# A change to a kernel

A Trainium2 kernel in Tile. Each change is traced through the code before it is run; then its result is given, and at the end why.

## The inputs

From the reference program:

~~~python
D_MODEL = 1024
BATCH = 1
SEQ = 512
DEPTH = 2
N_EVEN = (DEPTH + 1) // 2
N_ODD = DEPTH // 2
RET_HEADS = 4
RET_DK = 128
RET_DV = 256
RET_CHUNK = 128
ROPE_BASE = 10000.0
RET_QK = RET_HEADS * RET_DK
RET_V = RET_HEADS * RET_DV
SSM_HEADS = 16
SSM_HEADDIM = 64
SSM_DINNER = SSM_HEADS * SSM_HEADDIM
SSM_STATE = 128
SSM_GROUPS = 2
SSM_CONV = 4
SSM_CHUNK = 128
SSM_XBC = SSM_DINNER + 2 * SSM_GROUPS * SSM_STATE
EVEN_SPLITS = [RET_QK, RET_QK, RET_V, RET_V, SSM_DINNER, SSM_XBC, SSM_HEADS]
EVEN_IN = sum(EVEN_SPLITS)
EVEN_MIX = RET_V + SSM_DINNER
CONF_DIM = D_MODEL // 2
CONF_KERNEL = 31
S5_DIM = D_MODEL // 2
S5_GROUP = 16
S5_GROUPS = S5_DIM // S5_GROUP
S5_STATE = 64
ODD_IN = 2 * CONF_DIM + S5_DIM
ODD_MIX = CONF_DIM + S5_DIM
D_FF = 2816
FFN_CONV = 3
EPS = 1e-6
kernel_name = "hybrid_retention_ssd_conformer_s5_trunk"
F32 = jnp.float32
_first_inputs = setup_inputs
_narrow_inputs = setup_inputs
~~~

The reference program's inputs, by name, type and shape:

~~~text
x: float32 [1, 512, 1024]
mix_norm: float32 [2, 1024]
e_w_in: float32 [1, 1024, 5648]
e_conv_w: float32 [1, 4, 1536]
e_conv_b: float32 [1, 1536]
e_dt_bias: float32 [1, 16]
e_a_log: float32 [1, 16]
e_d: float32 [1, 16]
e_ssm_norm: float32 [1, 1024]
e_w_out: float32 [1, 2048, 1024]
o_w_in: float32 [1, 1024, 1536]
o_dw_w: float32 [1, 31, 512]
o_dw_b: float32 [1, 512]
o_ln_g: float32 [1, 512]
o_ln_b: float32 [1, 512]
o_a_re: float32 [1, 32, 64]
o_a_im: float32 [1, 32, 64]
o_b_re: float32 [1, 32, 64, 16]
o_b_im: float32 [1, 32, 64, 16]
o_c_re: float32 [1, 32, 16, 64]
o_c_im: float32 [1, 32, 16, 64]
o_d: float32 [1, 512]
o_log_step: float32 [1, 32]
o_glu_w: float32 [1, 512, 512]
o_w_out: float32 [1, 1024, 1024]
ffn_norm: float32 [2, 1024]
ffn_w_up: float32 [2, 1024, 5632]
ffn_dw_w: float32 [2, 3, 5632]
ffn_dw_b: float32 [2, 5632]
ffn_w_down: float32 [2, 2816, 1024]
final_norm: float32 [1024]
~~~

## The kernel

This version passes the check below. Parts that the changes do not touch are left out, as marked.

~~~python
import math
from contextlib import nullcontext
import numpy as np
import concourse.bass as bass
import concourse.tile as tile
from concourse import mybir
F32 = mybir.dt.float32
F32R = mybir.dt.float32r
I32 = mybir.dt.int32
AF = mybir.ActivationFunctionType
ALU = mybir.AluOpType
P = 128
T = 512
NT = T // P
D = 1024
KC = D // P
DFF = 2816
NFF = DFF // P
EPS = 1e-6
RH = 4
SH = 16
NPAIR = SH // 2
POOLTAPS = {0: range(1, 31)}
PECONV = (2, 3)
# ... lines 25 to 30 left out
class Trunk:
    def __init__(self, ctx, tc, ins):
# ... lines 33 to 35 left out
        pool = lambda name, bufs, **kw: ctx.enter_context(tc.tile_pool(name=name, bufs=bufs, **kw))
# ... lines 37 to 48 left out
        self.onec = self.const.tile([P, 1], F32, name="onec")
        nc.vector.memset(self.onec, 1.0)
        nc.scalar.activation(self.small("warm", [P, 1], 1), self.onec, AF.Square)
        self.x = [self.xp.tile([P, T], F32, name=f"x{c}") for c in range(KC)]
    def unpack(self, name, items, eng):
        t = self.const.tile([P, sum(n for _, n in items)], F32, name=name)
        eng.dma_start(t, self.ins[name])
        at = 0
        for k, n in items:
            self.c[k] = t[:, at:at + n]
            at += n
    def pp(self, name):
        return self.psum.tile([P, T], F32, name=name, tag="pp", bufs=4)
    def ps(self, name):
        return self.psum.tile([P, T], F32, name=name, tag="ps", bufs=4)
    def tmp(self, name, n=T, dt=F32):
        return self.tp.tile([P, n], dt, name=name, tag="tmp", bufs=6)
    def slot(self, name, dt=F32):
        return self.sl.tile([P, T], dt, name=name, tag="slot", bufs=56)
    def small(self, name, shape, bufs=2, dt=F32):
        return self.sm.tile(shape, dt, name=name, tag=name, bufs=bufs)
    def wload(self, ap, n, eng=None):
        nc = self.nc
        raw = self.wp.tile([P, 1024], F32, name="wraw", tag="wraw", bufs=4)
        hi = self.wp.tile([P, 1024], F32R, name="whi", tag="whi", bufs=3)
        lo = self.wp.tile([P, 1024], F32R, name="wlo", tag="wlo", bufs=3)
        nc.sync.dma_start(raw[:, :n], ap)
        nc.scalar.copy(hi[:, :n], raw[:, :n])
        (eng or nc.vector).tensor_tensor(lo[:, :n], raw[:, :n], hi[:, :n].bitcast(F32), op=ALU.subtract)
        return hi, lo
    def split(self, src, hi, lo):
        self.nc.scalar.copy(hi, src)
        return self.nc.vector.tensor_tensor(lo, src, hi.bitcast(F32), op=ALU.subtract)
    def mm3(self, out, w, x, start, stop):
        mm = self.nc.tensor.matmul
        mm(out, lhsT=w[0], rhs=x[0], start=start, stop=False)
        mm(out, lhsT=w[0], rhs=x[1], start=False, stop=False)
        self.mark = mm(out, lhsT=w[1], rhs=x[0], start=False, stop=stop)
    def proj(self, out, ap, xs, start=True, stop=True, w=None, eng=None):
        nk = len(xs)
        hi, lo = w or self.wload(ap, nk * P, eng)
        for k in range(nk):
            s = slice(k * P, (k + 1) * P)
            self.mm3(out, (hi[:, s], lo[:, s]), xs[k], start and k == 0, stop and k == nk - 1)
    def rsqrt(self, v, shape, name):
        nc = self.nc
        y = self.small(name + "_y", shape)
        b = self.small(name + "_b", shape)
        i = self.small(name + "_i", shape, dt=I32)
        nc.vector.tensor_scalar(i, v.bitcast(I32), 1, None, op0=ALU.arith_shift_right)
        nc.vector.tensor_scalar(y.bitcast(I32), i, -1.0, float(0x5F3759DF), op0=ALU.mult, op1=ALU.add)
        for _ in range(3):
            nc.vector.tensor_tensor(b, y, y, op=ALU.mult)
            nc.vector.scalar_tensor_tensor(b, b, -0.5, v, op0=ALU.mult, op1=ALU.mult)
            nc.vector.scalar_tensor_tensor(y, b, 1.5, y, op0=ALU.add, op1=ALU.mult)
        return y
    def stat_add(self, st, src):
        nc = self.nc
        if "acc" not in st:
            st["acc"] = self.tmp("acc")
            nc.scalar.activation(st["acc"], src, AF.Square)
        else:
            sq = self.tmp("sq")
            nc.scalar.activation(sq, src, AF.Square)
            nc.vector.tensor_tensor(st["acc"], st["acc"], sq, op=ALU.add)
    def rstd_cols(self, acc, n, name):
        nc = self.nc
        p = self.ps("pstat")
        for t in range(NT):
            nc.tensor.matmul(p[:, t:t + 1], lhsT=acc[:, t * P:(t + 1) * P], rhs=self.onec, start=True, stop=True)
        v = self.small(name + "_v", [P, NT])
        nc.vector.tensor_scalar(v, p[:, :NT], 1.0 / n, EPS, op0=ALU.mult, op1=ALU.add)
        return self.rsqrt(v, [P, NT], name)
    def rows(self, col):
        nc = self.nc
        p = self.ps("prow")
        for t in range(NT):
            nc.tensor.transpose(p[:, t * P:(t + 1) * P], col[:, t:t + 1].to_broadcast([P, P]), self.ident)
        r = self.tp.tile([P, T], F32, name="R", tag="R", bufs=2)
        nc.vector.tensor_copy(r, p)
        return r
    def norm_begin(self, gname):
        return dict(g=self.c["g_" + gname], h=[None] * KC)
    def norm_chunk(self, st, c, stat=True):
        nc = self.nc
        x = self.x[c]
        hi = self.slot("xh", F32R)
        lo = self.slot("xl", F32R)
        g = st["g"][:, c:c + 1]
        nc.scalar.activation(hi, x, AF.Copy, scale=g)
        nc.vector.scalar_tensor_tensor(lo, x, g, hi.bitcast(F32), op0=ALU.mult, op1=ALU.subtract)
        st["h"][c] = (hi, lo)
        if stat:
            self.stat_add(st, x)
    def norm_end(self, st):
        st["col"] = self.rstd_cols(st["acc"], D, "rs")
        st["R"] = self.rows(st["col"])
    def ffn(self, l, st, nxt, aside=None, out=None):
# ... lines 147 to 174 left out
        nst = self.norm_begin(nxt)
        spans = [slice(k, min(k + 8, NFF)) for k in range(0, NFF, 8)]
        wdn = lambda c, s: ins[f"wdn{l}"][c, :, s.start * P:s.stop * P]
        for c in range(KC if out is None else KC - 1):
            p = self.pp("pdn")
# ... lines 180 to 184 left out
            else:
                self.stat_add(nst, self.x[c])
                self.gain(nst, c, slice(0, T))
        if out is None:
            return nst
        c = KC - 1
        w = [self.wload(wdn(c, s), (s.stop - s.start) * P) for s in spans]
        HT = T // 2
        for t in range(2):
            ts = slice(t * HT, (t + 1) * HT)
            p = self.pp("pdn")[:, :HT]
            for i, s in enumerate(spans):
# ... lines 197 to 202 left out
    def gain(self, st, c, ts):
        self.nc.gpsimd.tensor_scalar(self.x[c][:, ts], self.x[c][:, ts], st["g"][:, c:c + 1], 1.0, op0=ALU.mult,
                                     op1=ALU.mult)
    def finish(self, st, half, out):
        nc = self.nc
        ts = slice(half * T // 2, (half + 1) * T // 2)
        last = self.tmp("sq")[:, :T // 2]
        nc.scalar.activation(last, self.x[KC - 1][:, ts], AF.Square)
        self.gain(st, KC - 1, ts)
        if half == 0:
            st["p"] = self.ps("pstat")
            for t in range(NT):
                nc.tensor.matmul(st["p"][:, t:t + 1], lhsT=st["acc"][:, t * P:(t + 1) * P], rhs=self.onec, start=True,
                                 stop=True)
        p = st["p"][:, 2 * half:]
        for t in range(2):
            mark = nc.tensor.matmul(p[:, NT + t:NT + t + 1], lhsT=last[:, t * P:(t + 1) * P], rhs=self.onec, start=True,
                                    stop=True)
        v = self.small("fin_v", [P, 2])
        nc.vector.tensor_scalar(v, p[:, :2], 1.0 / D, EPS, op0=ALU.mult, op1=ALU.add)
        nc.vector.scalar_tensor_tensor(v, p[:, NT:NT + 2], 1.0 / D, v, op0=ALU.mult, op1=ALU.add)
        rs = self.rsqrt(v, [P, 2], "fin")
        for t in range(2):
            row = slice((2 * half + t) * P, (2 * half + t + 1) * P)
            for i in range(2):
                p = self.ps("pfin") if i else self.pp("pfin")
                with self.tc.issue_after(mark.ins):
                    for c in range(4):
# ... lines 231 to 237 left out
    def load_params(self):
        self.unpack("c2", PACK2, self.nc.gpsimd)
        self.dw = [self.c[f"dw{l}"].rearrange("p (j k) -> p j k", k=3) for l in range(2)]
        self.db = [self.c[f"db{l}"] for l in range(2)]
    def load_x(self):
# ... lines 243 to 245 left out
        for c in range(KC):
            nc.sync.dma_start(self.x[c], self.ins["xT"][c])
            self.norm_chunk(st, c, False)
            if c in WV0:
                n = min([k for k in (*WV0, KC) if k > c]) - c
# ... lines 251 to 256 left out
    def even(self, st):
        nc = self.nc
        ins = self.ins
        C = self.c
        tri, cb, dtb, alog, dsk, snw = [C[k] for k in ("tri", "cb", "dtb", "alog", "dsk", "snw")]
        cw = C["cw"].rearrange("p (j k) -> p j k", k=4)
        ones = self.const.tile([P, P], F32, name="ones")
        nc.vector.memset(ones, 1.0)
        xs = st["h"]
        def cproj(j, w=None):
            p = self.pp("pxbc")
            self.proj(p, ins["wxbc"][j], xs, w=w)
            return p
        mm = nc.tensor.matmul
        pv = [self.ps("pv0") for _ in range(NT)]
        for k in range(KC):
            hi, lo = st["w"][k]
            for t in range(NT):
                xh, xl = [x[:, t * P:(t + 1) * P] for x in xs[k]]
                o = pv[t][:, :272]
                mm(o, lhsT=xh, rhs=hi, start=k == 0, stop=False)
                mm(o, lhsT=xh, rhs=lo, start=False, stop=False)
                mm(o, lhsT=xl, rhs=hi, start=False, stop=k == KC - 1)
        CH = [P, NT, SH]
        sm = lambda n: self.small(n, CH, bufs=1)
        xd, e, z, z2, q, dt, dA, acs, dec, cdl = [sm("dt" + str(i)) for i in range(10)]
        v0 = [(self.slot("vh", F32R), self.slot("vl", F32R)) for _ in range(2)]
        for t in range(NT):
            self.split(pv[t][:, :256], *[v[:, 256 * (t % 2):256 * (t % 2) + 256] for v in v0[t // 2]])
            nc.scalar.copy(xd[:, t, :], pv[t][:, 256:272])
        first = [cproj(8), cproj(10)]
        for c in range(KC):
            self.stat_add(st, self.x[c])
        self.norm_end(st)
        R, col = st["R"], st["col"]
        bc = lambda t: t.unsqueeze(1).to_broadcast(CH)
        for t in range(NT):
            nc.vector.scalar_tensor_tensor(xd[:, t, :], xd[:, t, :], col[:, t:t + 1], dtb, op0=ALU.mult, op1=ALU.add)
# ... lines 295 to 306 left out
        ea = self.const.tile([P, SH], F32, name="ea")
        nc.scalar.activation(ea, alog, AF.Exp)
        nc.vector.scalar_tensor_tensor(dA, dt, -1.0, bc(ea), op0=ALU.mult, op1=ALU.mult)
        flat = lambda t: t.rearrange("p c h -> p (c h)")
        p = self.ps("pacs")
        nc.tensor.matmul(p[:, 0:64], lhsT=tri, rhs=flat(dA), start=True, stop=True)
        nc.tensor.matmul(p[:, 64:128], lhsT=ones, rhs=flat(dA), start=True, stop=True)
        nc.vector.tensor_copy(flat(acs), p[:, 0:64])
        nc.vector.tensor_tensor(flat(dec), p[:, 64:128], flat(acs), op=ALU.subtract)
        nc.scalar.activation(dec, dec, AF.Exp)
        nc.scalar.activation(flat(cdl), p[:, 64:128], AF.Exp)
        p = self.ps("pacsT")
        for c in range(NT):
            nc.tensor.matmul(p[:SH, c * P:(c + 1) * P], lhsT=dA[:, c, :], rhs=tri, start=True, stop=True)
        acsT = self.tmp("acsT")
        nc.scalar.copy(acsT[:SH], p[:SH])
        acd = self.dram.tile([SH, T], F32, name="acd")
        self.dma_mark = nc.gpsimd.dma_start(acd, acsT[:SH])
# ... lines 325 to 339 left out
        def group(g):
            pre = first if g == 0 else [None, None]
            Bt, Ct[g] = conv(8 + g, "BT", pre[0]), conv(10 + g, "CT", pre[1])
            p = self.ps("pcb")
            for c in range(NT):
                s = slice(c * P, (c + 1) * P)
                nc.tensor.matmul(p[:, s], lhsT=Bt[:, s], rhs=Ct[g][:, s], start=True, stop=True)
            m = self.slot("cbm")
            nc.vector.tensor_tensor(m.rearrange("p (c i) -> p c i", i=P), p.rearrange("p (c i) -> p c i", i=P),
                                    tri.unsqueeze(1).to_broadcast([P, NT, P]), op=ALU.mult)
            cbm[g] = m
            p = self.ps("pBk")
            for c in range(NT - 1):
                s = slice(c * P, (c + 1) * P)
                nc.tensor.transpose(p[:, s], Bt[:, s], self.ident)
            b = self.slot("Bk")
            nc.scalar.copy(b[:, :384], p[:, :384])
            Bk[g] = b
        mix = [None] * 16
        def pair(pr, grp):
# ... lines 360 to 369 left out
            E = self.slot("E")
# ... lines 371 to 373 left out
            for h in range(2):
                for c in range(NT):
                    s = slice(c * P, (c + 1) * P)
                    nc.vector.tensor_scalar(ar[h][:, s], ar[h][:, s], acs[:, c, 2 * pr + h:2 * pr + h + 1], 0.0,
                                            op0=ALU.subtract, op1=ALU.min)
                nc.scalar.activation(ar[h], ar[h], AF.Exp)
                nc.vector.tensor_tensor(ar[h], ar[h], cbm[g], op=ALU.mult)
            p = self.ps("pX")
            for c in range(NT):
                s = slice(c * P, (c + 1) * P)
                nc.tensor.transpose(p[:, s], xc[:, s], self.ident)
            X = self.slot("X")
            v4 = lambda t: t.rearrange("p (c h q) -> p c h q", h=2, q=64)
            hb = lambda t, n: t[:, :n, 2 * pr:2 * pr + 2].unsqueeze(3).to_broadcast([P, n, 2, 64])
            nc.vector.tensor_tensor(v4(X), v4(p), hb(dt, NT), op=ALU.mult)
            XD = self.slot("XD")
            nc.vector.tensor_tensor(v4(XD[:, :384]), v4(X[:, :384]), hb(dec, NT - 1), op=ALU.mult)
            p = self.ps("pst")
            for c in range(NT - 1):
                s = slice(c * P, (c + 1) * P)
                nc.tensor.matmul(p[:, s], lhsT=Bk[g][:, s], rhs=XD[:, s], start=True, stop=True)
            pv = self.slot("prev")
            nc.scalar.copy(pv[:, 0:P], p[:, 0:P])
            for c in range(1, NT - 1):
                for h in range(2):
                    a0, a1 = (c - 1) * P + h * 64, c * P + h * 64
                    nc.vector.scalar_tensor_tensor(pv[:, a1:a1 + 64], pv[:, a0:a0 + 64],
                                                   cdl[:, c, 2 * pr + h:2 * pr + h + 1], p[:, a1:a1 + 64],
                                                   op0=ALU.mult, op1=ALU.add)
            po = self.ps("pyo")
            for c in range(1, NT):
                s = slice(c * P, (c + 1) * P)
                nc.tensor.matmul(po[:, s], lhsT=pv[:, (c - 1) * P:c * P], rhs=Ct[g][:, s], start=True, stop=True)
            pd = self.ps("pyd")
            for h in range(2):
                for c in range(NT):
                    s = slice(c * P, (c + 1) * P)
                    nc.tensor.matmul(pd[64 * h:64 * h + 64, s], lhsT=X[:, c * P + 64 * h:c * P + 64 * h + 64],
                                     rhs=ar[h][:, s], start=True, stop=True)
            y = self.slot("y")
            nc.vector.scalar_tensor_tensor(y, xc, dsk[:, pr:pr + 1], pd, op0=ALU.mult, op1=ALU.add)
# ... lines 415 to 419 left out
        def group_norm(g, grp, ys):
            Rg = self.rows(self.rstd_cols(grp["acc"], 512, "gn"))
            for i in range(4):
                pr = 4 * g + i
                y = ys[i]
                nc.vector.scalar_tensor_tensor(y, y, snw[:, pr:pr + 1], Rg, op0=ALU.mult, op1=ALU.mult)
                hi, lo = self.slot("mh", F32R), self.slot("ml", F32R)
                self.split(y, hi, lo)
                mix[8 + pr] = (hi, lo)
# ... lines 429 to 434 left out
        def rot(ap, name):
            p = self.pp("pqk")
            self.proj(p, ap, xs)
            o = self.slot(name)
            t2 = self.tmp("rot")
            nc.scalar.copy(t2[0:64], p[64:128])
            nc.scalar.copy(t2[64:128], p[0:64])
            nc.vector.tensor_tensor(o, p, cosR, op=ALU.mult)
            nc.vector.tensor_tensor(t2, t2, sinR, op=ALU.mult)
            nc.vector.tensor_tensor(o, o, t2, op=ALU.add)
            return o
        def values(h):
            pv = [self.pp("pv") for _ in range(2)]
            wv = [self.wload(ins["wv"][h - 1, half], 1024) for half in range(2)]
            for t in range(NT):
                o = pv[t // 2][:, 256 * (t % 2):256 * (t % 2) + 256]
                ts = slice(t * P, (t + 1) * P)
                for kc in range(KC):
                    hi, lo = wv[kc // 4]
                    s = slice((kc % 4) * 256, (kc % 4) * 256 + 256)
                    mm(o, lhsT=xs[kc][0][:, ts], rhs=hi[:, s], start=kc == 0, stop=False)
                    mm(o, lhsT=xs[kc][0][:, ts], rhs=lo[:, s], start=False, stop=False)
                    mm(o, lhsT=xs[kc][1][:, ts], rhs=hi[:, s], start=False, stop=kc == KC - 1)
            v = [(self.slot("vh", F32R), self.slot("vl", F32R)) for _ in range(2)]
            for i in range(2):
                self.split(pv[i], *v[i])
            return v
        def head(h):
# ... lines 463 to 467 left out
            for a in range(NT):
                n = T - a * P
                p = self.ps("psc")
                nc.tensor.matmul(p[:, :n], lhsT=k[:, a * P:(a + 1) * P], rhs=q[:, a * P:], start=True, stop=True)
                s = self.tmp("sT")
                nc.vector.scalar_tensor_tensor(s[:, :n], p[:, :n], col[:, a:a + 1], tab[:, :n], op0=ALU.mult,
# ... lines 474 to 479 left out
            for f in range(2):
# ... lines 481 to 485 left out
                gs.append(g)
            py = [self.ps("py") for _ in range(2)]
            bs = self.small("bs", [P, NT, 6])
            mv = self.small("mv", [P, NT, 2])
# ... lines 490 to 502 left out
            for b in range(NT):
                s = slice(256 * (b % 2), 256 * (b % 2) + 256)
                nc.scalar.activation(yn[b // 2][:, s], py[b // 2][:, s], AF.Identity, scale=rs[:, b:b + 1],
                                     bias=nm[:, b:b + 1])
            for f in range(2):
                p = self.ps("pyT")
                for b in range(NT):
                    c0 = 256 * (b % 2) + f * P
# ... lines 511 to 515 left out
        def outp(k0, c, last=None):
            p = self.pp("po")
            self.proj(p, ins["weo"][c, :, k0 * P:(k0 + 4) * P], mix[k0:k0 + 4])
            add = nc.vector.tensor_tensor(self.x[c], self.x[c], p, op=ALU.add)
            if last is not None:
                self.norm_chunk(last, c)
            return add
# ... lines 523 to 526 left out
        def run(*prs):
            for pr in prs:
                ys[pr // 4].append(pair(pr, grp[pr // 4]))
        def outs(k0, half, last=None):
            for c in range(4 * half, 4 * half + 4):
                self.add_mark = outp(k0, c, last)
# ... lines 533 to 556 left out
    def s5_prep(self):
# ... lines 558 to 563 left out
        def sm(shape=S16):
            n_[0] += 1
            return self.s5p.tile(shape, F32, name=f"s5_{n_[0]}")
        def ld(name, shape):
            t = sm(shape)
            nc.gpsimd.dma_start(t, ins[name])
            return t
        with self.tc.issue_after(self.dma_mark.ins), self.tc.issue_after(self.add_mark.ins):
            lr, li, ls = ld("s5ar", S16), ld("s5ai", S16), ld("s5ls", S16)
            half = lambda: [t for s_ in [self.slot("s5m")] for t in
                            (s_[:, :256].rearrange("p (a c) -> p a c", c=16),
                             s_[:, 256:].rearrange("p (a c) -> p a c", c=16))]
            (br, bi), (cr, ci), (bbr, bbi), (bt, nci) = half(), half(), half(), half()
            for t_, n in ((br, "s5br"), (bi, "s5bi"), (cr, "s5cr"), (ci, "s5ci")):
                nc.gpsimd.dma_start(t_, ins[n])
            step, x, th, k, m1, m8, s, c, si, co = [sm() for _ in range(10)]
            magic = 12582912.0
            t, t2_, xc, kk = [sm() for _ in range(4)]
            ki = self.s5p.tile(S16, I32, name="s5ki")
# ... lines 583 to 595 left out
            dv = nc.vector.tensor_tensor
            pexp(step, ls)
            dv(x, lr, step, op=ALU.mult)
            pexp(m1, x)
            dv(m8, m1, m1, op=ALU.mult)
            dv(m8, m8, m8, op=ALU.mult)
            dv(m8, m8, m8, op=ALU.mult)
            dv(th, li, step, op=ALU.mult)
            nc.vector.tensor_scalar(k, th, 1.0 / (2 * math.pi), magic, op0=ALU.mult, op1=ALU.add)
            nc.vector.tensor_scalar(k, k, -magic, None, op0=ALU.add)
# ... lines 606 to 628 left out
            dv(t, e, li, op=ALU.mult)
            dv(fi, fi, t, op=ALU.subtract)
            dv(fi, fi, den, op=ALU.mult)
            nc.vector.tensor_scalar(nci, ci, -1.0, None, op0=ALU.mult)
# ... lines 633 to 639 left out
            def cmul(o_r, o_i, ar, ai, xr, xi, t):
                tt(o_r, ar, xr, op=ALU.mult)
                tt(t, ai, xi, op=ALU.mult)
                tt(o_r, o_r, t, op=ALU.subtract)
                tt(o_i, ar, xi, op=ALU.mult)
                tt(t, ai, xr, op=ALU.mult)
                tt(o_i, o_i, t, op=ALU.add)
            eng.memset(pr[:, :, 0], 1.0)
            eng.memset(pi[:, :, 0], 0.0)
            for m in (1, 2, 4):
                b = lambda t: t[:, :, m:m + 1].to_broadcast([P, 16, m])
                d, r = slice(m + 1, 2 * m + 1), slice(1, m + 1)
                cmul(pr[:, :, d], pi[:, :, d], pr[:, :, r], pi[:, :, r], b(pr), b(pi), pt[:, :, 0:m])
            S256 = [P, 16, 16]
            b = lambda t: t.unsqueeze(2).to_broadcast(S256)
            cmul(bbr, bbi, b(fr), b(fi), br, bi, bt)
            pw2_ = self.slot("s5p2")
# ... lines 657 to 662 left out
            self.w1d = self.dram.tile([2, 4, P, T], F32, name="w1d")
            self.w2d = self.dram.tile([2, 64, 8, T], F32, name="w2d")
            self.tpd = self.dram.tile([P, 8, 8, 64], F32, name="tpd")
            self.rotd = self.dram.tile([3, 2, P, T], F32, name="rotd")
# ... lines 667 to 680 left out
        W = {}
        def rot(h):
            a, b_, c_, d_ = [self.slot(n) for n in ("rotc", "rots", "rott", "rho")]
            v = lambda t: t.rearrange("p (a k) -> p a k", k=64)
            hs = slice(8 * h, 8 * h + 8)
            eng.memset(v(a)[:, :, 0], 1.0)
            eng.memset(v(b_)[:, :, 0], 0.0)
            for n in range(6):
                m = 1 << n
                bc = lambda t: t[:, hs].unsqueeze(2).to_broadcast([P, 8, m])
                d, r = slice(m, 2 * m), slice(0, m)
                cmul(v(a)[:, :, d], v(b_)[:, :, d], v(a)[:, :, r], v(b_)[:, :, r], bc(rots[n][0]), bc(rots[n][1]),
                     v(c_)[:, :, r])
# ... lines 694 to 697 left out
        def weights(q):
            qs = slice(4 * q, 4 * q + 4)
            sh = [P, 4, 8, 16]
            v = lambda t: t.rearrange("p (a j c) -> p a j c", a=4, j=8)
            pw = lambda t: t[:, qs, :].unsqueeze(3).to_broadcast(sh)
            mt = lambda t: t[:, qs, :].unsqueeze(2).to_broadcast(sh)
            w1r, w1i, w2r, w2i, t1, t2 = [self.slot(n) for n in ("w1r", "w1i", "w2r", "w2i", "s5t", "s5u")]
            cmul(v(w1r), v(w1i), pw(qr), pw(qi), mt(bbr), mt(bbi), v(t1))
            V = nc.vector.tensor_tensor
            V(v(w2r), pw(wr), mt(cr), op=ALU.mult)
            V(v(t2), pw(wi), mt(nci), op=ALU.mult)
            V(w2r, w2r, t2, op=ALU.add)
            V(v(w2i), pw(wr), mt(nci), op=ALU.mult)
            V(v(t2), pw(wi), mt(cr), op=ALU.mult)
            V(w2i, w2i, t2, op=ALU.subtract)
            W[q] = (w1r, w1i, w2r, w2i, t1, t2)
        def store(q):
            w1r, w1i, w2r, w2i, t1, t2 = W.pop(q)
            for ri, w in enumerate((w2r, w2i)):
                for g2 in range(2):
                    dma(self.w2d[ri].rearrange("n b (a g x) -> n (b a) g x", a=2, g=2)[:, 4 * q:4 * q + 4, g2, :],
                        w[64 * g2:64 * g2 + 64].rearrange("n (a x) -> n a x", a=4))
            for ri, (w, o) in enumerate(((w1r, t1), (w1i, t2))):
                p = self.ps("pw1")
                for i in range(4):
                    s = slice(i * P, (i + 1) * P)
                    nc.tensor.transpose(p[:, s], w[:, s], self.ident)
                nc.scalar.copy(o, p)
                dma(self.w1d[ri, q], o)
            p = self.ps("pG")
            for a in range(4):
                o = p[:, a * 32:a * 32 + 32]
                c = slice((4 * q + a) * 32, (4 * q + a) * 32 + 32)
                nc.tensor.matmul(o, lhsT=w1r[:, a * P:(a + 1) * P], rhs=cdr[:, c], start=True, stop=False)
                nc.tensor.matmul(o, lhsT=w1i[:, a * P:(a + 1) * P], rhs=cdi[:, c], start=False, stop=True)
            nc.vector.tensor_tensor(gt[:, q * P:(q + 1) * P], gt[:, q * P:(q + 1) * P], p[:, :P], op=ALU.add)
        def toep():
            for i in range(8):
                n = P - 16 * i
                dma(self.tpd[0:n, :, i, :], gt[16 * i:, :].rearrange("p (b x) -> p b x", b=8))
                if i:
                    dma(self.tpd[n:, :, i, :], zt[n:, :].rearrange("p (b x) -> p b x", b=8))
        nop = lambda q: None
        for f, q in ((weights, 0), (weights, 1), (nop, 0), (store, 0), (weights, 2), (store, 1), (weights, 3), (store, 2),
                     (rot, 0), (store, 3), (rot, 1), (nop, 0)):
            f(q)
            yield
        toep()
    def odd(self, st):
        nc = self.nc
        ins = self.ins
        xs = st["h"]
        kb, lg, lb = [self.c[k] for k in ("kb", "lg", "lb")]
        kw = self.c["kw"].rearrange("p (i k) -> p i k", k=31)
        mm = nc.tensor.matmul
        V = nc.vector.tensor_tensor
        cin, cv = [None] * 4, [None] * 4
        def glu_in(i):
            pa = self.pp("pca")
            self.proj(pa, ins["wca"][i], xs)
            pg = self.pp("pcg")
            self.proj(pg, ins["wcg"][i], xs)
            if "R" not in st:
                self.norm_end(st)
            R = st["R"]
            if i in PECONV:
                a = self.tmp("ca")
            else:
                a = self.tp.tile([P, T], F32, name="cp", tag="cp", bufs=2) if i in POOLTAPS else self.slot("ca")
            b = self.tmp("cg")
            V(a, pa, R, op=ALU.mult)
            V(b, pg, R, op=ALU.mult)
            nc.scalar.activation(b, b, AF.Sigmoid)
            if i in PECONV:
                x2 = [self.slot("cx") for _ in range(2)]
                for g in range(2):
                    own, oth = slice(64 * g, 64 * g + 64), slice(64 - 64 * g, 128 - 64 * g)
                    V(x2[g][own], a[own], b[own], op=ALU.mult)
                    nc.vector.memset(x2[g][oth, 0:1], 0.0)
                    nc.scalar.copy(x2[g][oth, 1:], x2[g][own, :T - 1])
                cin[i] = x2
                return
            V(a, a, b, op=ALU.mult)
            cin[i] = a
            o = self.slot(f"cv{i}")
            nc.scalar.activation(o, a, AF.Identity, scale=kw[:, i, 30:31], bias=kb[:, i:i + 1])
            cv[i] = o
            pa = o
            if i in POOLTAPS and len(POOLTAPS[i]) < 30:
                pa = self.slot("cvp")
                nc.gpsimd.memset(pa, 0.0)
            for s in POOLTAPS.get(i, ()):
                t = self.tp.tile([P, T], F32, name="prod", tag="prod", bufs=1)
                nc.gpsimd.tensor_scalar(t, a, kw[:, i, 30 - s:31 - s], 1.0, op0=ALU.mult, op1=ALU.mult)
                nc.gpsimd.tensor_tensor(pa[:, s:], pa[:, s:], t[:, :T - s], op=ALU.add)
            cvp[i] = pa
        cvp = {}
        def conv(i, shifts=range(1, 31), after=None):
            a = cv[i]
            shifts = [s for s in shifts if s not in POOLTAPS.get(i, ())]
            for n, s in enumerate(shifts):
                with self.tc.issue_after(after.ins) if after and not n else nullcontext():
                    nc.vector.scalar_tensor_tensor(a[:, s:], cin[i][:, :T - s], kw[:, i, 30 - s:31 - s], a[:, s:],
                                                   op0=ALU.mult, op1=ALU.add)
        def conv_loads(i):
            for h in range(4):
                t = self.slot("kd")
                ld(t, ins["kd"][PECONV.index(i), :, h * T:(h + 1) * T])
                kd.setdefault(i, []).append(t)
        def conv_pe(i):
            p = self.ps("pcv")
            for j in range(16):
                s = 2 * j
                for g in range(2):
                    w = kd[i][j // 4][:, (j % 4) * P + 64 * g:(j % 4) * P + 64 * g + 64]
                    mm(p[64 * g:64 * g + 64, s:], lhsT=w, rhs=cin[i][g][:, :T - s], start=j == 0, stop=j == 15)
            cv[i] = cvp[i] = self.slot(f"cv{i}")
            nc.scalar.activation(cv[i], p, AF.Identity, bias=kb[:, i:i + 1])
        us, sst, kd = {}, {}, {}
        def s5_state(q):
            p = self.pp("pu")
            self.proj(p, ins["wu"][q], xs)
            if "R" not in st:
                self.norm_end(st)
            uf = self.slot("uf")
            V(uf, p, st["R"], op=ALU.mult)
            u2 = [self.slot("u2")[:64].rearrange("p (g x) -> p g x", g=4) for _ in range(2)]
            for b in range(2):
                p = self.ps("pu2")
                for j in range(4):
                    nc.tensor.transpose(p[:64, j * P:(j + 1) * P], uf[:, 4 * b + j::8], self.ident)
                for e in range(2):
                    nc.scalar.copy(u2[e].rearrange("p g (j c) -> p j g c", c=16)[:, 4 * b:4 * b + 4],
                                   p[:64].rearrange("p (j g c) -> p j g c", j=4, g=8)[:, :, 4 * e:4 * e + 4])
            p = self.ps("puT")
            for g in range(8):
                nc.tensor.transpose(p[:, g * 64:g * 64 + 64], u2[g // 4][:, g % 4, :], self.ident[:64, :64])
            u = self.slot("us")
            nc.scalar.copy(u, p)
            us[q] = u
            w1, rot = s5w[q]
            co, si, rho = rot[:, 0, :], rot[:, 1, :], s5rho[q // 2][:, 256 * (q % 2):256 * (q % 2) + 256]
            p = self.ps("pS")
            for ri in range(2):
                for g in range(8):
                    a = 256 * ri + 64 * (g // 2)
                    mm(p[64 * (g % 2):64 * (g % 2) + 64, a:a + 64], lhsT=w1[ri][:, g * 64:g * 64 + 64],
                       rhs=u[:, g * 64:g * 64 + 64], start=True, stop=True)
            pr, pi = p[:, :256], p[:, 256:]
            t = [self.tmp("s5rot", 256) for _ in range(4)]
            V(t[0], pr, co, op=ALU.mult)
            V(t[1], pi, si, op=ALU.mult)
            V(t[0], t[0], t[1], op=ALU.add)
            V(t[2], pi, co, op=ALU.mult)
            V(t[3], pr, si, op=ALU.mult)
            V(t[2], t[2], t[3], op=ALU.subtract)
            nc.vector.tensor_tensor_scan(t[1], rho, t[0], 0.0, op0=ALU.mult, op1=ALU.add)
            nc.vector.tensor_tensor_scan(t[3], rho, t[2], 0.0, op0=ALU.mult, op1=ALU.add)
            t0, t2 = t[0], t[2]
            t4, t5 = self.tmp("s5rot", 256), self.tmp("s5rot", 256)
            V(t0, t[1], co, op=ALU.mult)
            V(t2, t[3], si, op=ALU.mult)
            V(t4, t[3], co, op=ALU.mult)
            V(t5, t[1], si, op=ALU.mult)
            s_ = self.slot("sst")
            sv = s_.rearrange("p (a g k) -> p a g k", a=4, g=2)
            nc.vector.memset(sv[:, :, :, 0], 0.0)
            kv = lambda x, g2: x[64 * g2:64 * g2 + 64].rearrange("p (a k) -> p a k", k=64)[:, :, :63]
            for g2 in range(2):
                V(sv[0:64, :, g2, 1:], kv(t0, g2), kv(t2, g2), op=ALU.subtract)
                V(sv[64:128, :, g2, 1:], kv(t4, g2), kv(t5, g2), op=ALU.add)
            sst[q] = s_
        ss = [None] * 4
        def s5_y(q):
            y2 = [self.slot("y2")[:64].rearrange("p (i x) -> p i x", i=4) for _ in range(2)]
            p = self.ps("pY")
            for gl in range(4):
                for step in range(2):
                    for b in range(2):
                        tp_, w2 = outw[q][b]
                        g = 4 * b + gl
                        ks = slice(g * 64, g * 64 + 64)
                        o = p[64 * b:64 * b + 64, gl * P:(gl + 1) * P]
                        if step == 0:
                            mm(o, lhsT=us[q][:, ks],
                               rhs=tp_.rearrange("p (i g c) -> p i g c", i=8, g=4)[:, :, gl, :], start=True, stop=False)
                        else:
                            mm(o, lhsT=sst[q][:, ks], rhs=w2[:, gl * P:(gl + 1) * P], start=False, stop=True)
            for b in range(2):
                for e in range(2):
                    nc.scalar.copy(y2[e].rearrange("p i (g c) -> p g i c", c=16)[:, 4 * b:4 * b + 4],
                                   p[64 * b:64 * b + 64].rearrange("p (g i c) -> p g i c", g=4, i=8)[:, :, 4 * e:4 * e + 4])
            return y2
        def s5_gelu(q, y2):
            p = self.ps("pyT")
            for i in range(8):
                nc.tensor.transpose(p[:, i * 64:i * 64 + 64], y2[(7 - i) // 4][:, (7 - i) % 4, :], self.ident[:64, :64])
            s_ = self.slot("sg")
            nc.scalar.activation(s_.rearrange("p (k i) -> p i k", i=8), p.rearrange("p (i k) -> p i k", i=8),
                                 AF.Gelu_apprx_tanh)
            ss[q] = s_
        ld = nc.sync.dma_start
        s5w, s5rho, outw, y2 = {}, {}, {}, {}
        sx, ev = [None] * 4, [None] * 4
        def s5_loads(q):
            w1 = [self.slot("w1") for _ in range(2)]
            for ri in range(2):
                ld(w1[ri], self.w1d[ri, q])
            rot = self.slot("rot").rearrange("p (r x) -> p r x", r=2)
            ld(rot, self.rotd[0:2, q // 2, :, 256 * (q % 2):256 * (q % 2) + 256].rearrange("r p x -> p r x"))
            s5w[q] = (w1, rot)
            if q % 2 == 0:
                rho = self.slot("rho")
                ld(rho, self.rotd[2, q // 2])
                s5rho[q // 2] = rho
        def out_loads(r):
            outw[r] = []
            for b in range(2):
                tp_, w2 = self.slot("toep"), self.slot("w2")
                ld(tp_, self.tpd[:, 2 * r + b].rearrange("p i x -> p (i x)"))
                ld(w2, self.w2d[:, :, 2 * r + b, :].rearrange("r n x -> (r n) x"))
                outw[r].append((tp_, w2))
        def s5_split(q):
            s5_gelu(q, y2[q])
            hi, lo = self.slot("sh", F32R), self.slot("slo", F32R)
            ev[q] = self.split(ss[q], hi, lo)
            sx[q] = (hi, lo)
        glu_in(0)
        s5_loads(0)
        s5_loads(1)
        s5_state(0)
        glu_in(1)
        s5_state(1)
        s5_loads(2)
        s5_loads(3)
        s5_state(2)
        s5_state(3)
        for i in PECONV:
            conv_loads(i)
        glu_in(2)
        for q in range(4):
            out_loads(q)
        glu_in(3)
        conv_pe(2)
        y2[0] = s5_y(0)
        for q in range(1, 4):
            y2[q] = s5_y(q)
            s5_split(q - 1)
        s5_split(3)
        conv_pe(3)
        conv(1)
        mix = [None] * 8
        for m in range(4):
            p = self.pp("pgl")
            self.proj(p, ins["wgl"][m], sx)
            t = self.tmp("sgm")
            sig = nc.scalar.activation(t, p, AF.Sigmoid)
            V(t, t, ss[m], op=ALU.mult)
            hi, lo = self.slot("mh", F32R), self.slot("ml", F32R)
            ev.append(self.split(t, hi, lo))
            mix[4 + m] = (hi, lo)
        def out_s5(cs):
            for c in cs:
                p = self.pp("po")
                self.proj(p, ins["woo"][c, :, 4 * P:], mix[4:])
                V(self.x[c], self.x[c], p, op=ALU.add)
        out_s5(range(2))
        bs, mv = self.small("bs4", [P, NT, 4, 6], 1), self.small("mv", [P, NT, 2])
        pt = [self.ps("pLN") for _ in range(NT)]
        with self.tc.issue_after(self.mark.ins):
            for i in (2, 3, 0, 1):
                for t in range(NT):
                    s = slice(i * P, (i + 1) * P)
                    nc.tensor.transpose(pt[t][:, s], cv[i][:, t * P:(t + 1) * P], self.ident)
                    nc.vector.bn_stats(bs[:, t, i, :], pt[t][:, s])
        for t in range(NT):
            nc.vector.bn_aggr(mv[:, t, :], bs[:, t])
        with self.tc.issue_after(sig.ins):
            nc.scalar.activation(self.small("warm", [P, 1], 1), self.onec, AF.Silu)
        ve = self.small("ve", [P, NT])
        nc.vector.tensor_scalar(ve, mv[:, :, 1], EPS, None, op0=ALU.add)
        rs = self.rsqrt(ve, [P, NT], "gr")
        nm = self.small("nm", [P, NT])
        nc.vector.scalar_tensor_tensor(nm, mv[:, :, 0], -1.0, rs, op0=ALU.mult, op1=ALU.mult)
        zs = []
        for t in range(NT):
            z = self.slot("ln")
            if t % 2 == 0:
                nc.scalar.activation(z, pt[t], AF.Identity, scale=rs[:, t:t + 1], bias=nm[:, t:t + 1])
            else:
                nc.vector.tensor_scalar(z, pt[t], rs[:, t:t + 1], nm[:, t:t + 1], op0=ALU.mult, op1=ALU.add)
            zs.append(z)
        out_s5(range(2, KC))
        for i in range(4):
            p = self.ps("pLNT")
            for t in range(NT):
                nc.tensor.transpose(p[:, t * P:(t + 1) * P], zs[t][:, i * P:(i + 1) * P], self.ident)
            z = self.tmp("lnc")
            nc.scalar.activation(z, p, AF.Silu, scale=lg[:, i:i + 1], bias=lb[:, i:i + 1])
            hi, lo = self.slot("mh", F32R), self.slot("ml", F32R)
            self.split(z, hi, lo)
            mix[i] = (hi, lo)
        nst = self.norm_begin("ffn1")
        for c in range(KC):
            p = self.pp("po")
            self.proj(p, ins["woo"][c, :, :4 * P], mix[:4])
            nc.vector.tensor_tensor(self.x[c], self.x[c], p, op=ALU.add)
            self.norm_chunk(nst, c)
        return nst
def wtiles(w):
    k, m = w.shape
    return w.reshape(k // P, P, m // P, P).transpose(2, 1, 0, 3).reshape(m // P, P, k)
def chunks(v):
    return np.moveaxis(v.reshape(-1, P, *v.shape[1:]), 1, 0)
def tables():
    i = np.arange(P)
    ident = np.eye(P, dtype=np.float32)
    tri = (i[:, None] <= i[None, :]).astype(np.float32)
    inv = np.float32(10000.0) ** (-np.arange(0, P, 2, dtype=np.float32) / np.float32(P))
    ang = (np.arange(T, dtype=np.float32)[None, :] * inv.astype(np.float32)[:, None]).astype(np.float64)
    cos = np.concatenate([np.cos(ang), np.cos(ang)]).astype(np.float32)
    sin = np.concatenate([-np.sin(ang), np.sin(ang)]).astype(np.float32)
    logg = np.log1p(-(2.0 ** (-5.0 - np.arange(RH))))
    diff = np.arange(T)[None, :] - i[:, None]
    ret = np.where(diff >= 0, np.exp(np.maximum(diff, 0) * logg[:, None, None]) * P ** -0.5, 0.0).astype(np.float32)
    return dict(ident=ident, tri=tri, cosT=cos, sinT=sin, ret=ret)
def layout(i):
    n = {k: np.asarray(v) for k, v in i.items()}
    o = tables()
    o["xT"] = n["x"][0].T.reshape(KC, P, T)
    c = {"ident": o.pop("ident"), "tri": o.pop("tri")}
    for name, v in (("mix0", n["mix_norm"][0]), ("ffn0", n["ffn_norm"][0]), ("mix1", n["mix_norm"][1]),
                    ("ffn1", n["ffn_norm"][1]), ("final", n["final_norm"])):
        c["g_" + name] = chunks(v)
    for l in range(2):
        o[f"wup{l}"] = wtiles(n["ffn_w_up"][l])
        o[f"wdn{l}"] = wtiles(n["ffn_w_down"][l])
        c[f"dw{l}"] = chunks(n["ffn_dw_w"][l].T)
        c[f"db{l}"] = chunks(n["ffn_dw_b"][l])
    w = n["e_w_in"][0]
    o["wq"], o["wk"] = wtiles(w[:, 0:512]), wtiles(w[:, 512:1024])
    o["wv"] = w[:, 1024:2048].reshape(2, 4, P, RH, 256).transpose(3, 0, 2, 1, 4)[1:].reshape(RH - 1, 2, P, 1024)
    o["wg"], o["wz"], o["wxbc"] = wtiles(w[:, 2048:3072]), wtiles(w[:, 3072:4096]), wtiles(w[:, 4096:5632])
    o["wv0"] = np.concatenate([w[:, 1024:1280].reshape(KC, P, 256), w[:, 5632:].reshape(KC, P, SH)],
                              axis=2).transpose(1, 0, 2).reshape(P, KC * 272)
    c["cw"], c["cb"] = chunks(n["e_conv_w"][0].T), chunks(n["e_conv_b"][0])
    c["dtb"] = np.tile(n["e_dt_bias"][0][None], (P, 1))
    c["alog"] = np.tile(n["e_a_log"][0][None], (P, 1))
# ... lines 1046 to 1060 left out
    c["lg"], c["lb"] = chunks(n["o_ln_g"][0]), chunks(n["o_ln_b"][0])
    gn = lambda v: np.moveaxis(v.reshape(16, P, *v.shape[2:]), 1, 0)
    o["s5ar"], o["s5ai"] = gn(n["o_a_re"][0]), gn(n["o_a_im"][0])
    o["s5ls"] = gn(np.repeat(n["o_log_step"][0][:, None], 64, axis=1))
# ... lines 1065 to 1077 left out
def trunk(tc, ins, out):
    from contextlib import ExitStack
    with ExitStack() as ctx:
        k = Trunk(ctx, tc, ins)
        st = k.load_x()
        st = k.even(st)
        st = k.ffn(0, st, "mix1", k.s5_prep())
        st = k.odd(st)
        k.ffn(1, st, "final", out=out)
def kernel(**inputs):
    import concourse.bacc as bacc
    from concourse.bass_utils import run_bass_kernel_spmd
    nc = bacc.Bacc("TRN2", target_bir_lowering=False, num_devices=1)
    arrays, ins = {}, {}
    for name, a in layout(inputs).items():
        arrays[f"in_{name}_dram"] = a
        ins[name] = nc.dram_tensor(f"in_{name}_dram", a.shape, mybir.dt.from_np(a.dtype), kind="ExternalInput").ap()
    out = nc.dram_tensor("out_0_dram", (T, D), F32, kind="ExternalOutput").ap()
# ... lines 1096 to 1100 left out
~~~

## The check

Each version is built for the chip and then run in the instruction-level simulator with its race detector on. The run must end, and the outputs must be finite and agree with the reference within bounds. A version can fail by a data race, a semaphore race, a deadlock, NaN or inf, wrong values, a read of memory that it has not written, or a refusal by the build. The simulator fills memory that was never written with NaN and refuses most reads of bytes that still belong to an earlier tile. Tile gives a tile its slot at its first write; tiles of one tag take their slots in the order in which the code first writes them, while other ready work may be reordered; a deadlock over slots is found when the kernel is built.

## Change 1, to the kernel above

~~~diff
--- before.py
+++ after.py
@@ -860,19 +860,18 @@
             V(t4, t[3], co, op=ALU.mult)
             V(t5, t[1], si, op=ALU.mult)
             s_ = self.slot("sst")
-            sv = s_.rearrange("p (a g k) -> p a g k", a=4, g=2)
+            sv = s_.rearrange("p (r a k) -> p r a k", r=2, a=4)
             nc.vector.memset(sv[:, :, :, 0], 0.0)
-            kv = lambda x, g2: x[64 * g2:64 * g2 + 64].rearrange("p (a k) -> p a k", k=64)[:, :, :63]
-            for g2 in range(2):
-                V(sv[0:64, :, g2, 1:], kv(t0, g2), kv(t2, g2), op=ALU.subtract)
-                V(sv[64:128, :, g2, 1:], kv(t4, g2), kv(t5, g2), op=ALU.add)
-            sst[q] = s_
+            kv = lambda x: x.rearrange("p (a k) -> p a k", k=64)[:, :, :63]
+            V(sv[:, 0, :, 1:], kv(t0), kv(t2), op=ALU.subtract)
+            V(sv[:, 1, :, 1:], kv(t4), kv(t5), op=ALU.add)
+            sst[q] = sv
         ss = [None] * 4
         def s5_y(q):
             y2 = [self.slot("y2")[:64].rearrange("p (i x) -> p i x", i=4) for _ in range(2)]
             p = self.ps("pY")
             for gl in range(4):
-                for step in range(2):
+                for step in range(3):
                     for b in range(2):
                         tp_, w2 = outw[q][b]
                         g = 4 * b + gl
@@ -882,7 +881,9 @@
                             mm(o, lhsT=us[q][:, ks],
                                rhs=tp_.rearrange("p (i g c) -> p i g c", i=8, g=4)[:, :, gl, :], start=True, stop=False)
                         else:
-                            mm(o, lhsT=sst[q][:, ks], rhs=w2[:, gl * P:(gl + 1) * P], start=False, stop=True)
+                            n = slice(64 * (gl % 2), 64 * (gl % 2) + 64)
+                            mm(o, lhsT=sst[q][n, step - 1, g // 2, :], rhs=w2[n, step - 1, gl // 2, :], start=False,
+                               stop=step == 2)
             for b in range(2):
                 for e in range(2):
                     nc.scalar.copy(y2[e].rearrange("p i (g c) -> p g i c", c=16)[:, 4 * b:4 * b + 4],
@@ -915,7 +916,11 @@
             for b in range(2):
                 tp_, w2 = self.slot("toep"), self.slot("w2")
                 ld(tp_, self.tpd[:, 2 * r + b].rearrange("p i x -> p (i x)"))
-                ld(w2, self.w2d[:, :, 2 * r + b, :].rearrange("r n x -> (r n) x"))
+                w2 = w2.rearrange("p (r a x) -> p r a x", r=2, a=2)
+                for g2 in range(2):
+                    for ri in range(2):
+                        ld(w2[64 * g2:64 * g2 + 64, ri],
+                           self.w2d[ri, :, 2 * r + b, :].rearrange("n (a g x) -> n a g x", a=2, g=2)[:, :, g2, :])
                 outw[r].append((tp_, w2))
         def s5_split(q):
             s5_gelu(q, y2[q])
~~~

### Trace

1. The hunks, in order.
- `s5_state`: `sv` becomes a view `[128, r=2, a=4, k=64]` of the same "sst" slot. Four half-height `V` ops become two full-height ones, and `sst[q]` is now the view.
- `s5_y` loop: `step` runs over 3 values instead of 2.
- `s5_y` else branch: the K=128 matmul becomes two K=64 matmuls, both operands sliced by `n`, into the same PSUM tile `p` ("pY", tag "ps").
- `out_loads`: `w2` is viewed as `[128, r=2, a=2, x=128]` and filled by four DMAs from `w2d` instead of one. The slot count is unchanged.

2. Is `sv` fully written? `t0`, `t2`, `t4`, `t5` are [128,256], so `kv` gives [128,4,63], matching `sv[:, r, :, 1:]`. The memset covers k=0 for every r and a. That makes 2·4·64 = 512 columns on 128 partitions, all written before `s5_y`. Both inputs of each `V` start at partition 0.

3. Layout of the state. In `s5_state`, group g lands on partitions `64 * (g % 2)` and columns `64 * (g // 2)`. So partition = g2·64 + n and a = g//2.
- Old: `sst[:, ks]` with g = 2a + g2, real part in rows 0–63, imaginary part in rows 64–127.
- New: `sst[q][n, step-1, g // 2, :]`, with n chosen by `gl % 2`. Since g = 4b + gl, g%2 = gl%2.
- g=0: rows 0–63, a=0. g=5 (b=1, gl=1): rows 64–127, a=2. g=7: rows 64–127, a=3.
- step 1 takes r=0 (`t0 - t2`), step 2 takes r=1 (`t4 + t5`). The indices agree with the old ones.

4. Layout of `w2`. `w2d` is [2,64,8,512]. The old tile had partition (r n) and column gl·128 + x.
- `store` writes with `"n b (a g x) -> n (b a) g x"`, a=2, g=2, so gl = 2a + g.
- The new load puts `w2d[ri, n, 2r+b, (a, g2, x)]` at partition 64·g2 + n, position [ri, a, x].
- The read `w2[n, step - 1, gl // 2, :]` has g2 = gl%2 and a = gl//2, the same 128 columns as before. For gl=3: partitions 64–127, a=1, source columns 384–511.
- The four DMAs write disjoint regions (two partition halves × two ri), each [64,2,128], together the whole tile. The partition is dim 0 on the SBUF side, and runs are 512 bytes.
- The sum Σ_n re·w2[0] + Σ_n im·w2[1] equals the old K=128 contraction.

5. Operand legality. lhsT is [64,64] and rhs is [64,128], both fp32 in SBUF, both starting at partition 0 (gl even) or 64 (gl odd). The output is [64,128] at PSUM partition 64·b. The Trainium skill, "TensorE: Matmul & The Clock Gate", says the tile row follows the operands' start partition and the column follows the output's, at 0/32/64/96. All four positions (0|64, 0|64) are legal, so a build refusal has no ground here.

6. Accumulation bits. `p` is [128,512] fp32, 2 KiB per partition, one bank. b=0 writes quadrants 0–1 and b=1 quadrants 2–3.
- For each gl: step 0 has `start=True`, clears the bank's bits on its quadrants and sets columns gl·128 to gl·128+127. Steps 1 and 2 add there.
- The next gl's start clears bits only after the earlier group has stopped, and the data stays.
- The two b groups are open together, but in different quadrants. The values come out right if the writes do not collide.

7. Neighbours on TensorE. Issue order, as (step, b: row range → PSUM partitions, columns):
- gl=0: (0,0: rows 0–127 → 0–63, 0–127), (0,1: rows 0–127 → 64–127), (1,0: rows 0–63 → 0–63), (1,1: rows 0–63 → 64–127), (2,0), (2,1) likewise.
- gl=1: (0,0: rows 0–127 → 0–63, columns 128–255), (0,1), then (1,0: rows 64–127 → 0–63), (1,1: rows 64–127 → 64–127), (2,0), (2,1).
- gl=2 repeats gl=0's rows, and gl=3 repeats gl=1's.

Before the change every matmul into "pY" had K=128 on the full rows, so only column tiles differed. Now bank × quadrants 0–1 receives writes from row tile 0–63 (gl=0, 2) and row tile 64–127 (gl=1, 3), and quadrants 2–3 likewise.

8. Can two different row tiles write that bank at once? The Trainium skill, "PSUM — Partial Sum Buffer", says different column tiles may share a bank, different row tiles may not at the same time, and software has to synchronise them. It measured the collision for row tiles of one tiling mode.
- The writes (gl=0, step 2, b=0) and (gl=1, step 1, b=0) are both 64×64 tiles, on rows 0–63 and rows 64–127, in the same bank and quadrants.
- No line places a wait between them. They share one tile, and two TensorE instructions get queue order only from Tile, which is not enough across row tiles.
- Between them stand (gl=0, 2, 1), (gl=1, 0, 0) and (gl=1, 0, 1). The last two span all 128 rows and overlap the array cells of both neighbours.

9. Do those full-row matmuls close the suspicion? The TensorE page states that matmuls start and end in program order. That does not say an earlier matmul has finished its PSUM writes before a later one starts, and the same page describes the drain of one overlapping the fill of the next.
- Whether a full-row matmul in between serialises two row tiles, the Trainium skill does not say.
- Physical overlap looks less likely with two matmuls in between, but no semaphore orders the pair.
- (gl=1, 0, 0) on rows 0–127 and (gl=1, 1, 0) on rows 64–127 also differ in row tile and write the same bytes. The suspicion stays open.

10. Remaining places.
- The ScalarE copies out of `p` depend on the tile's matmuls through Tile.
- The `w2d` writes in `store` and the new reads are tracked on the DRAM tile as before.
- `out_loads` now issues 40 DMAs instead of 16 on the sync queue. Slots are first written in the same order, so no new slot cycle arises.
- SBUF and PSUM use do not grow.

11. Weighing. Shapes, indices, coverage and accumulation bits all close, so wrong values, NaN, unwritten reads and deadlock have no support. The open point is steps 7–9: from q=0, gl=1 onward, matmuls from row tiles 0–63 and 64–127 write one bank × quadrant with queue order only. The pattern is present on every schedule. The doubt is whether the intervening full-row matmuls count as separating them, in which case the version passes. The forecast is a PSUM bank conflict reported as a data race in `s5_y(0)`.

Verdict before the run: it fails with a data race (chance of passing: 42 in 100).

### Result

The version failed with a data race.

~~~text
PsumBankConflict: PSUM bank conflict (core 0): PE WRITE(pY_7864) and the earlier PE WRITE(pY_7864) both use PSUM bank 3, partitions 0-31, and nothing orders them: the earlier instruction is PE instruction #4105 and engine PE is only synchronized with PE instructions through #4043. PSUM collision: two Tensor Engine matmuls from different row tiles (stationary operands at SBUF partitions 0 and 64, tiling mode 64x64) write the same PSUM bank quadrant (partitions 0-63 and 0-63) without ordering. The PE array runs different row tiles of one tiling mode concurrently; on trn2 this is NRT error 1004 (PSUM_COLLISION) at 4 or more fp32 columns per matmul and silently wrong sums at 1-2 columns.
Prior Instruction I-7869 :  PE Matmult wait:S[DMAHW5_49]>=400 out=[dt.float32@pY_7864_set:[[512, 64], [1, 128]]] in=[dt.float32@w2_7697_set+256:[[512, 64], [1, 128]], dt.float32@sst_7220_set+256:[[512, 64], [1, 64]]] start_tensor_calc=False stop_tensor_calc=True tile_size=(64, 64) tile_position=(0, 0) 
Current Instruction I-7873 :  PE Matmult wait:S[DMAHW6_49]>=400 out=[dt.float32@pY_7864_set+128:[[512, 64], [1, 128]]] in=[dt.float32@w2_7697_set+32768:[[512, 64], [1, 128]], dt.float32@sst_7220_set+32768:[[512, 64], [1, 64]]] start_tensor_calc=False stop_tensor_calc=False tile_size=(64, 64) tile_position=(64, 0) 
~~~

## Trying a fix

Steps 7 and 8 name this fault: I-7869 is (gl=0, step 2, b=0) at tile position (0, 0), I-7873 is (gl=1, step 1, b=0) at (64, 0). Both write `pY_7864`, bank 3. One PSUM tile per `gl % 2` removes the shared bank.

~~~diff
--- before.py
+++ after.py
@@ -870,5 +870,5 @@
         def s5_y(q):
             y2 = [self.slot("y2")[:64].rearrange("p (i x) -> p i x", i=4) for _ in range(2)]
-            p = self.ps("pY")
+            p = [self.ps("pY") for _ in range(2)]
             for gl in range(4):
                 for step in range(3):
@@ -877,5 +877,5 @@
                         g = 4 * b + gl
                         ks = slice(g * 64, g * 64 + 64)
-                        o = p[64 * b:64 * b + 64, gl * P:(gl + 1) * P]
+                        o = p[gl % 2][64 * b:64 * b + 64, (gl // 2) * P:(gl // 2 + 1) * P]
                         if step == 0:
                             mm(o, lhsT=us[q][:, ks],
@@ -887,6 +887,8 @@
             for b in range(2):
                 for e in range(2):
-                    nc.scalar.copy(y2[e].rearrange("p i (g c) -> p g i c", c=16)[:, 4 * b:4 * b + 4],
-                                   p[64 * b:64 * b + 64].rearrange("p (g i c) -> p g i c", g=4, i=8)[:, :, 4 * e:4 * e + 4])
+                    for h in range(2):
+                        nc.scalar.copy(y2[e].rearrange("p i (g c) -> p g i c", c=16)[:, 4 * b + h:4 * b + 4:2],
+                                       p[h][64 * b:64 * b + 64, :2 * P].rearrange("p (g i c) -> p g i c", g=2,
+                                                                                  i=8)[:, :, 4 * e:4 * e + 4])
             return y2
         def s5_gelu(q, y2):
~~~

Each bank now receives 64-row matmuls from one row tile only: rows 0–63 for even `gl`, 64–127 for odd. Full-row step 0 remains in both banks, a different tiling mode that the message did not flag. The eight copies read exactly the 256 written columns and restore the group order. Two of the four "ps" slots are held together, and the copies free them. The remaining risk is full-row writes beside 64-row ones, or a fault the first one hid. Chance of passing: 86 in 100.

The patched version passed the check.

The run confirms that one PSUM tile per row tile removes the reported conflict, and the check found no second fault behind it; the patched version was not run on a chip. The patch cures the fault, adds no wait between the two row tiles and keeps the whole change. It gives up one more "ps" slot per `s5_y` call and makes eight ScalarE copies of four. No other printed place needs mending.

## Why change 1 failed

The rule is in the message and in the Trainium skill, "PSUM — Partial Sum Buffer": different row tiles of one tiling mode must not write one bank × quadrant unsynchronised, even at disjoint columns. The original kernel was protected because every "pY" matmul used all 128 rows. On a chip, an overlap at 128 columns gives error 1004; whether the full-row matmuls in between prevent that overlap was not run.

The trace in hindsight. Step 8 decided it, naming the reported pair exactly.

Step 8's "The last two… overlap the array cells of both neighbours" is false for (gl=1, 0, 1): it uses array columns 64–127, the pair columns 0–63. Step 9's "two matmuls in between" undercounts; there are three, two of them full-row.

The result settles the doubt of steps 9 and 11 for the checker only: full-row matmuls do not separate the pair. Step 9's second pair, full-row step 0 then step 1 on rows 64–127, spans two tiling modes. It remains in the patched version, which passed with it; it was not run on a chip.

Step 11's `s5_y(0)` is likely; the message names no q. Step 10's DRAM tracking rested on builder behaviour and the left-out `dma`.

To carry over. When a K=128 matmul is split into K=64 matmuls whose operands start at partitions 0 and 64, list each matmul's row tile with its PSUM bank × quadrant. Two row tiles of one tiling mode that would write one bank × quadrant need a wait or an explicit drain between them, or different bank × quadrants, even at disjoint columns, and the checker does not accept other matmuls in between as ordering.
